# A change to a kernel

A Trainium2 kernel in Tile. Each change is traced through the code before it is run; then its result is given, and at the end why.

## The inputs

From the reference program:

~~~python
D_MODEL = 1024
BATCH = 1
SEQ = 256
DEPTH = 2
N_MEM = 256
D_MIX = D_MODEL
SB_HEADS = 8
SB_HEAD_DIM = (D_MIX // 2) // SB_HEADS
SB_WIDTH = SB_HEADS * SB_HEAD_DIM
SB_BLOCK = 128
RET_HEADS = 4
RET_HEAD_DIM = (D_MIX // 2) // RET_HEADS
RET_WIDTH = RET_HEADS * RET_HEAD_DIM
RET_CHUNK = 128
ROPE_BASE = 10000.0
IN_COLS = 3 * SB_WIDTH + 4 * RET_WIDTH
XA_HEADS = 4
XA_HEAD_DIM = D_MODEL // XA_HEADS
PEER_HEADS = 8
PEER_NKEYS = 128
PEER_N_EXPERTS = PEER_NKEYS * PEER_NKEYS
PEER_DQ = 256
PEER_TOPK = 16
PEER_CHUNK = 128
EPS = 1e-6
kernel_name = "hybrid_sb_retention_peer_trunk"
_drawn_inputs = setup_inputs
def setup_inputs(seed: int = 0) -> dict:
    key = jax.random.key(seed)
    ks = jax.random.split(key, 20)
    f32 = jnp.float32
    def nrm(k, shape, scale):
        return jax.random.normal(k, shape, f32) * scale
    def gain(k, shape):
        return 1.0 + 0.01 * jax.random.normal(k, shape, f32)
    L, D = DEPTH, D_MODEL
    return {
        "x": nrm(ks[0], (BATCH, SEQ, D), 1.0),
        "mem": nrm(ks[1], (BATCH, N_MEM, D), 1.0),
        "mix_norm": gain(ks[2], (L, D)),
        "w_in": nrm(ks[3], (L, D, IN_COLS), D ** -0.5),
        "sb_norm": gain(ks[4], (L, SB_WIDTH)),
        "ret_norm": gain(ks[5], (L, RET_WIDTH)),
        "w_out": nrm(ks[6], (L, D_MIX, D), 0.5 * D_MIX ** -0.5),
        "xa_norm": gain(ks[7], (L, D)),
        "mem_norm": gain(ks[8], (L, D)),
        "xa_wq": nrm(ks[9], (L, D, D), D ** -0.5),
        "xa_wkv": nrm(ks[10], (L, D, 2 * D), D ** -0.5),
        "xa_wo": nrm(ks[11], (L, D, D), 0.5 * D ** -0.5),
        "peer_norm": gain(ks[12], (L, D)),
        "peer_wq": nrm(ks[13], (L, D, PEER_HEADS * PEER_DQ), D ** -0.5),
        "peer_keys": nrm(ks[14], (L, PEER_HEADS, 2, PEER_NKEYS, PEER_DQ // 2), (PEER_DQ // 2) ** -0.5),
        "peer_u": nrm(ks[15], (L, PEER_N_EXPERTS, D), D ** -0.5),
        "peer_v": nrm(ks[16], (L, PEER_N_EXPERTS, D), 0.25),
        "final_norm": gain(ks[17], (D,)),
    }
def setup_inputs(seed=0):
    import zlib
    import numpy as np
    out = dict(_drawn_inputs(seed))
    spreads = {}
    factors = {'mix_norm': 3.189,
     'sb_norm': 4.095,
     'ret_norm': 5.113,
     'xa_norm': 8.0,
     'mem_norm': 8.0,
     'peer_norm': 2.868,
     'final_norm': 5.748}
    for name, (base, spread) in spreads.items():
        noise = np.random.default_rng([zlib.crc32(name.encode()), seed]).standard_normal(out[name].shape)
        drawn = base * np.exp(spread * noise) if base else spread * noise
        out[name] = __import__('jax').numpy.asarray(drawn.astype(out[name].dtype))
    for name, factor in factors.items():
        out[name] = (out[name] * factor).astype(out[name].dtype)
    return out
~~~

## The kernel

This version passes the check below. Parts that the changes do not touch are left out, as marked.

~~~python
import math
from collections import deque
from contextlib import ExitStack
import numpy as np
import concourse.bass as bass
import concourse.tile as tile
from concourse import mybir
F32 = mybir.dt.float32
F32R = mybir.dt.float32r
F16 = mybir.dt.float16
U32 = mybir.dt.uint32
AF = mybir.ActivationFunctionType
OP = mybir.AluOpType
AX = mybir.AxisListType
L, S, D, M = 2, 256, 1024, 256
KT = D // 128
SBH, SBD = 8, 64
RH, RD = 4, 128
XH, XD = 4, 256
# ... lines 20 to 27 stand in the diff
        self.units = units
        self.ahead = ahead
        self.raws = raws
        self.raw_pool = ctx.enter_context(tc.tile_pool(name="raw", bufs=raws))
        self.hl_pool = ctx.enter_context(tc.tile_pool(name="hl", bufs=ahead + 1))
        self.raw = {}
        self.hl = {}
        self.nl = self.np_ = self.n = 0
    def load(self, upto):
        while self.nl < min(upto, len(self.units)):
            r = self.raw_pool.tile([128, 1024], F32, name="raw")
            self.nc.sync.dma_start(r, self.units[self.nl])
            self.raw[self.nl] = r
            self.nl += 1
    def prep(self, upto):
        while self.np_ < min(upto, len(self.units)):
            self.load(self.np_ + 1)
            r = self.raw.pop(self.np_)
            hi = self.hl_pool.tile([128, 1024], F32R, name="hi")
            self.nc.scalar.copy(hi, r)
            lo = self.hl_pool.tile([128, 1024], F32R, name="lo")
            self.nc.vector.tensor_sub(lo, r, hi.bitcast(F32))
            self.hl[self.np_] = (hi, lo)
            self.np_ += 1
            self.load(self.np_ + self.raws)
    def get(self, held=0):
        self.load(self.raws)
        self.prep(self.n + self.ahead + 1 - held)
        r = self.hl.pop(self.n)
        self.n += 1
        return r
# ... lines 59 to 65 stand in the diff
                return
            if c is None:
                break
            credit -= c
        yield
class Side:
    def __init__(self):
        self.tasks = []
    def add(self, g):
        self.tasks.append(g)
        return g
    def later(self, g, n=1):
        def f():
            for _ in range(n):
                yield
            yield from g
        return self.add(f())
    def tick(self):
        for g in list(self.tasks):
            if next(g, self) is self:
                self.tasks.remove(g)
    def drain(self, *gs):
        while any(g in self.tasks for g in gs):
            self.tick()
def build(tc, ctx, a):
    nc = tc.nc
    V, A, G, T = nc.vector, nc.scalar, nc.gpsimd, nc.tensor
    ctx.enter_context(tc.manual_schedule())
    def pool(stack, name, bufs=1, **kw):
# ... lines 95 to 101 stand in the diff
        units += [a["w_in_a"][l, b, j] for b in (1, 2, 0, 3, 4) for j in range(4)]
        units += [a["wkv_b"][l, i] for i in range(8)]
        units += [a["w_out"][l, b, j] for b, j in split2]
        units += [a["wkv_a"][l, 0, j] for j in range(4)]
        units += [a["wq"][l, i] for i in range(8)]
        units += [a["wkv_a"][l, 1, j] for j in range(4)]
# ... lines 108 to 115 stand in the diff
    mm = pool(ctx, "mm", 4, space=PS)
    st = Stream(tc, ctx, units)
# ... lines 118 to 125 stand in the diff
    V.memset(warm, 0.0)
    A.copy(warm[:, 0:1], warm[:, 1:2])
    nc.scalar.dma_start(cm, a["c_main"])
    nc.scalar.dma_start(gains, a["gains"])
    for b in range(2):
        for tt in range(2):
            nc.sync.dma_start(x[:, tt, b * 512:b * 512 + 512], x_in[:, tt, b * 512:b * 512 + 512])
# ... lines 133 to 144 stand in the diff
            pend.pop(0)()
    def unit(f):
        hi, lo = st.get()
        f(hi, lo)
        flush()
        side.tick()
    def a_mm(src, j, ps, hi, lo):
        h3 = hi.rearrange("p (k n) -> p k n", k=2)
        l3 = lo.rearrange("p (k n) -> p k n", k=2)
        for kk in range(2):
            k = 2 * j + kk
            for tt in range(2):
                sh = src[:, k, tt * 128:(tt + 1) * 128]
                sl = src[:, k, 256 + tt * 128:256 + (tt + 1) * 128]
                T.matmul(ps[tt], sh, h3[:, kk], start=(k == 0), stop=False)
                T.matmul(ps[tt], sl, h3[:, kk], start=False, stop=False)
                T.matmul(ps[tt], sh, l3[:, kk], start=False, stop=(k == KT - 1))
    def a_block(src, evac):
        ps = [mm.tile([128, 512], F32, name="mm") for _ in range(2)]
        for j in range(4):
            unit(lambda hi, lo: a_mm(src, j, ps, hi, lo))
        for tt in range(2):
            pend.append(lambda tt=tt: evac(tt, ps[tt]))
    def a_blocks2(src, evac, ready):
        ps = [[mm.tile([128, 512], F32, name="mm") for _ in range(2)] for _ in range(2)]
# ... lines 170 to 178 left out
    def b_pair_halves(src, evac, mid):
        ps = mm.tile([128, 2, 256], F32, name="mm")
        ws = [st.get(), st.get(1)]
        for half in range(2):
            for i in range(2):
                h3, l3 = (w.rearrange("p (k n) -> p k n", k=KT) for w in ws[i])
                for k in range(4 * half, 4 * half + 4):
                    T.matmul(ps[:, i], h3[:, k], src[:, k, 0:256], start=(k == 0 and i == 0), stop=False,
                             skip_group_check=True)
                    T.matmul(ps[:, i], h3[:, k], src[:, k, 256:512], start=False, stop=False,
# ... lines 189 to 191 left out
                for k in range(4 * half, 4 * half + 4):
                    T.matmul(ps[:, i], l3[:, k], src[:, k, 0:256], start=False, stop=(k == KT - 1),
                             skip_group_check=True)
        pend.append(lambda: evac(0, ps))
        side.tick()
    def b_units(src, n, evac, first=0):
        for i in range(first, first + n):
            if i % 2 == 0:
                ps = mm.tile([128, 2, 256], F32, name="mm")
            def f(hi, lo):
                h3 = hi.rearrange("p (k n) -> p k n", k=KT)
                l3 = lo.rearrange("p (k n) -> p k n", k=KT)
                o = ps[:, i % 2]
                for k in range(KT):
                    T.matmul(o, h3[:, k], src[:, k, 0:256], start=(k == 0), stop=False)
                    T.matmul(o, h3[:, k], src[:, k, 256:512], start=False, stop=False)
                for k in range(KT):
                    T.matmul(o, l3[:, k], src[:, k, 0:256], start=False, stop=(k == KT - 1))
            unit(f)
            if i % 2:
                pend.append(lambda i=i, ps=ps: evac(i // 2, ps))
    def rstd_of(v, n):
        G.tensor_tensor(v, v, mhalf[:, 0:n], op=OP.pow)
    def split_g(src, dst, k0, gain, new_ps):
        ps = new_ps().rearrange("p (c t) -> p c t", c=2)
        for c in range(2):
            for tt in range(2):
                T.transpose(ps[:, c, tt * 128:tt * 128 + 128], src(tt, c), ident)
        for c in range(2):
            A.activation(dst[:, k0 + c, 0:256], ps[:, c], AF.Copy, scale=gain[:, c:c + 1])
        for c in range(2):
            V.scalar_tensor_tensor(dst[:, k0 + c, 256:512], ps[:, c], gain[:, c:c + 1],
                                   dst[:, k0 + c, 0:256].bitcast(F32), op0=OP.mult, op1=OP.subtract)
# ... lines 225 to 231 left out
    class Norm:
        def __init__(self, gain, dst, new_junk, new_ps):
            self.gain, self.dst, self.new_junk, self.new_ps = gain, dst, new_junk, new_ps
            self.ss = small.tile([128, 2, 2], F32, name="ss")
            self.r = small.tile([128, 2], F32, name="rstd")
        def squares(self, b, tts=(0, 1)):
            for tt in tts:
                A.activation(self.new_junk(), x[:, tt, b * 512:(b + 1) * 512], AF.Square,
                             accum_out=self.ss[:, tt, b:b + 1])
        def root(self, tts=slice(0, 2)):
            r_ = self.r[:, tts]
            V.tensor_add(r_, self.ss[:, tts, 0], self.ss[:, tts, 1])
            V.tensor_scalar(r_, r_, 1.0 / D, EPS, op0=OP.mult, op1=OP.add)
            rstd_of(r_, tts.stop - tts.start)
        def turn(self, b, squares=True):
            list(split_gs([x[:, tt, b * 512:(b + 1) * 512] for tt in range(2)], self.dst, 4 * b,
# ... lines 248 to 260 left out
    def normed_t(src, gain, dst, hn, new_ps):
        yield
        ss = small.tile([128, 2], F32, name="ss2")
        for tt in range(2):
            j = hn.tile([128, D], F32, name="hn")
            A.activation(j, src[:, tt], AF.Square, accum_out=ss[:, tt:tt + 1])
        yield
        V.tensor_scalar(ss, ss, 1.0 / D, EPS, op0=OP.mult, op1=OP.add)
# ... lines 269 to 271 left out
        for tt in range(2):
            h.append(hn.tile([128, D], F32, name="hn"))
            V.tensor_scalar(h[tt], src[:, tt], ss[:, tt:tt + 1], None, op0=OP.mult)
        yield
        yield
        for k0 in (0, 4):
            for _ in split_gs([h[tt][:, k0 * 128:] for tt in range(2)], dst, k0, gain[:, k0:k0 + 4], new_ps):
                yield
                yield
    nx = Norm(gains[:, 0, 0:8], hT, lambda: sp.tile([128, 512], F32, name="junk"), ps_of(mm, "mm"))
    nx.turn(0, False)
    b_pair_halves(hT, lambda i, ps: ev_kq(i, ps), nx.last_turn)
    c_sp.close()
    for l in range(L):
        c_mid, c_mix, c_ps = ExitStack(), ExitStack(), ExitStack()
        mid = pool(c_mid, "mid")
        mixp = pool(c_mix, "mixp", side="right")
        work = pool(c_mix, "work", 2, side="right")
# ... lines 290 to 294 left out
        m_in = a["mem"].rearrange("(a p) d -> p a d", p=128)
        g_mix, g_xa, g_mem, g_peer = (gains[:, l, 8 * i:8 * i + 8] for i in range(4))
        g_sb, g_ret = (gains[:, l, 32 + 4 * i:36 + 4 * i] for i in range(2))
        def load_task():
            for tt in range(2):
                nc.scalar.dma_start(memt[:, tt], m_in[:, tt])
                yield
            nc.scalar.dma_start(cx[:, 0:640], a["c_mix"][:, 0:640])
            yield
            for c in (640, 1408):
# ... lines 305 to 310 stand in the diff
        decay = cx[:, 640:].rearrange("p (h t) -> p h t", h=RH)
        nones = mixp.tile([128, 128], F32R, name="nones")
        ntri_r = mixp.tile([128, 128], F32R, name="ntri")
        memT = mid.tile([128, KT, 512], F32R, name="memT")
        oT = mid.tile([128, KT, 512], F32R, name="oT")
        rx = nx.r
        nrx = small.tile([128, 2], F32, name="nrx")
        rbc = mixp.tile([128, 256], F32, name="rbc")
        def rbc_task():
            ps = tp.tile([128, 512], F32, name="tp")
            for tt in range(2):
                T.transpose(ps[:, tt * 128:tt * 128 + 128], rx[:, tt:tt + 1].to_broadcast([128, 128]), ident)
            A.copy(rbc, ps[:, 0:256])
            V.tensor_scalar(nrx, rx, -1.0, None, op0=OP.mult)
            yield
        list(rbc_task())
        ksb = mixp.tile([128, 4, 256], F32, name="ksb")
        qz = mid.tile([128, 4, 2, 256], F32, name="b8")
        G.memset(qz[0:64, :, 1], 0.0)
        G.memset(qz[64:128, :, 0], 0.0)
        def ev_kq(i, ps):
            rb = rbc[:, None, :].to_broadcast([128, 2, 256])
            n = slice(i // 2 * 2, i // 2 * 2 + 2)
            if i % 2 == 0:
                V.tensor_tensor(ksb[:, n], ps, rb, op=OP.mult)
            else:
                for c in range(2):
                    V.scalar_tensor_tensor(qz[c * 64:c * 64 + 64, n, c], ps[c * 64:c * 64 + 64],
                                           SBD ** -0.5, rb[c * 64:c * 64 + 64], op0=OP.mult, op1=OP.mult)
                if i == 1:
                    t_sb.append(side.add(sb_task()))
# ... lines 342 to 344 left out
        def sb_task():
            am = []
            yield
            for gp in range(2):
                z = [att.tile([128, 512], F32, name="att") for _ in range(3)]
                for hh in range(4):
# ... lines 351 to 353 left out
                    T.matmul(z[hh // 2][:, (hh % 2) * 256:(hh % 2) * 256 + 256], kk[:, 0:128], qq,
                             start=(hh % 2 == 0), stop=False, skip_group_check=True)
                    T.matmul(z[2][:, hh * 128:hh * 128 + 128], kk[:, 128:256], qq[:, 128:256],
# ... lines 357 to 359 left out
                for i in range(3):
                    A.activation(e[:, i], z[i], AF.Abs)
                yield
                A.activation(e, e, AF.Exp, scale=-1.0)
                yield
                A.activation(e, e, AF.Ln, bias=1.0)
                yield
                for i in range(3):
                    V.scalar_tensor_tensor(e[:, i], z[i], 0.0, e[:, i], op0=OP.max, op1=OP.add)
# ... lines 369 to 371 left out
                mb = mask[:, None, :].to_broadcast([128, 4, 128])
                V.tensor_mul(e4[:, :, 0:128], e4[:, :, 0:128], mb)
                V.tensor_mul(e2, e2, mb)
                if not gp:
                    A.copy(ntri_r, ntri)
                    A.activation(nones, ntri, AF.Copy, scale=0.0, bias=-1.0)
                yield
                eh = work.tile([128, 3, 512], F32R, name="sbh", bufs=1)
                el = work.tile([128, 3, 512], F32R, name="sbl", bufs=1)
                A.copy(eh, e)
# ... lines 382 to 384 left out
                for part, last in ((eh, False), (el, True)):
                    p2 = part[:, 2].rearrange("p (h t) -> p h t", h=4)
                    for i in range(2):
                        T.matmul(z[i], ntri_r, part[:, i], start=False, stop=False, skip_group_check=True)
                        zz = z[i].rearrange("p (h t) -> p h t", h=2)
                        T.matmul(zz[:, :, 128:256], nones, p2[:, 2 * i:2 * i + 2], start=False, stop=last,
                                 skip_group_check=True)
                    T.matmul(z[2], ntri_r, part[:, 2], start=False, stop=last, skip_group_check=True)
                yield
                am.append(e)
                for i in range(2):
                    zz = z[i].rearrange("p (h t) -> p h t", h=2)
                    V.tensor_add(e4[:, 2 * i:2 * i + 2, 0:128], zz[:, :, 0:128],
                                 mneg[:, None, :].to_broadcast([128, 2, 128]))
                    A.activation(e4[:, 2 * i:2 * i + 2, 128:256], zz[:, :, 128:256], AF.Exp)
                V.tensor_add(e2, z[2].rearrange("p (h t) -> p h t", h=4),
                             mneg[:, None, :].to_broadcast([128, 4, 128]))
                if gp:
                    done.add("att")
                yield
                A.activation(e4[:, :, 0:128], e4[:, :, 0:128], AF.Exp)
                A.activation(e2, e2, AF.Exp)
                yield
            yield
            while not {"vsb", "rg"} <= done:
                yield
            pos, sqs = [], []
            for tt in range(2):
                po = mm.tile([128, 512], F32, name="mm")
                pos.append(po)
                for h in range(SBH):
# ... lines 416 to 419 left out
                    a0 = e[:, hh // 2, (hh % 2) * 256 + tt * 128:(hh % 2) * 256 + tt * 128 + 128]
                    T.matmul(o, a0, vv[:, 0], start=True, stop=(tt == 0))
                    if tt:
                        T.matmul(o, e[:, 2, hh * 128:hh * 128 + 128], vv[:, 1], start=False, stop=True)
                yield
            for tt in range(2):
                sq = work.tile([128, SBH, SBD], F32, name="w2", bufs=4)
                p3 = pos[tt].rearrange("p (h d) -> p h d", h=SBH)
                A.activation(sq, p3, AF.Square)
                r = small.tile([128, SBH], F32, name="r8")
                V.tensor_reduce(r, sq, axis=AX.X, op=OP.add)
                V.tensor_scalar(r, r, 1.0 / SBD, EPS, op0=OP.mult, op1=OP.add)
                rstd_of(r, SBH)
                sqs.append((sq, p3, r))
            yield
            for sq, p3, r in sqs:
                V.tensor_tensor(sq, p3, r[:, :, None].to_broadcast([128, SBH, SBD]), op=OP.mult)
            yield
            yield
            yield from split_gs([q[0].rearrange("p h d -> p (h d)") for q in sqs], oT, 0, g_sb, tp_)
# ... lines 440 to 492 left out
        def ret_task():
# ... lines 494 to 514 left out
            for tt in range(2):
                po = att.tile([128, 512], F32, name="att")
                pos.append(po)
                for h in range(RH):
                    o = po[:, h * 128:(h + 1) * 128]
                    c0 = (h % 2) * 256 + tt * 128
# ... lines 521 to 528 left out
            for tt in range(2):
                po = pos[tt]
                bs = small.tile([128, RH, 6], F32, name="bs")
                mv = small.tile([128, RH, 2], F32, name="mv")
# ... lines 533 to 536 left out
                rs = small.tile([128, RH], F32, name="rs4")
                V.tensor_scalar(rs, mv[:, :, 1], EPS, None, op0=OP.add)
                rstd_of(rs, RH)
                mvs.append((mv, rs))
                yield
            while "sg" not in done:
                yield
            for tt in range(2):
                mv, rs = mvs[tt]
                ro = work.tile([128, 512], F32, name="w2", bufs=4)
                for h in range(RH):
                    V.tensor_scalar(ro[:, h * 128:(h + 1) * 128], pos[tt][:, h * 128:(h + 1) * 128],
                                    mv[:, h, 0:1], rs[:, h:h + 1], op0=OP.subtract, op1=OP.mult)
                V.tensor_mul(ro, ro, sg[:, tt])
                ros.append(ro)
                yield
            yield
            yield from split_gs(ros, oT, 4, g_ret, tp_)
        t_mem = side.later(normed_t(memt, g_mem, memT, work, tp_), 2 + (l == 0))
        b_units(hT, 6, ev_kq, 2)
        flush()
        a_block(hT, ev_rot("q"))
        a_block(hT, ev_rot("k"))
        side.add(rot_t(0, "q"))
        def ev_v(dst, name):
            def ev(tt, ps):
                A.activation(dst[:, tt], ps, AF.Copy, scale=rx[:, tt:tt + 1])
                done.add(name)
            return ev
        a_block(hT, ev_v(vsb, "vsb"))
        side.add(rot_t(1, "k"))
        a_block(hT, ev_v(vr, "vr"))
        a_block(hT, ev_silu)
        kT = mid.tile([128, 8, 256], F32, name="kT")
        vx = mid.tile([128, 2, D], F32, name="vx")
        t_ret = side.add(ret_task())
        b_units(memT, 8, lambda i, ps: A.copy(kT[:, 2 * i:2 * i + 2], ps))
        flush()
        side.drain(*t_sb)
        w_ = work
        nx = Norm(g_xa, hT, lambda: w_.tile([128, 512], F32, name="w2", bufs=4),
                  ps_of(att, "att"))
        def w_out_ev(b, tt, ps):
            add_x(b, tt, ps)
            if tt:
                side.add(turn_task(nx, b))
# ... lines 583 to 585 left out
        a_blocks2(oT, w_out_ev, lambda j: side.drain(t_ret) if j == 2 else None)
        a_block(memT, lambda tt, ps: A.copy(vx[:, tt, 0:512], ps))
        c_mix.close()
        pin = pool(c_mix, "pin", side="right")
        c_xa = ExitStack()
        work = pool(c_xa, "xaw", 4, side="right")
        hTp = pin.tile([128, KT, 512], F32R, name="hTp")
        rx = small.tile([128, 2], F32, name="nrx")
        nrx = small.tile([128, 2], F32, name="nrx")
        V.tensor_scalar(rx, nx.r, XD ** -0.5, None, op0=OP.mult)
        V.tensor_scalar(nrx, nx.r, -XD ** -0.5, None, op0=OP.mult)
# ... lines 597 to 599 left out
        def xa_head(h):
            ps = att.tile([128, 2, 256], F32, name="att")
            for tt in range(2):
                for c in range(2):
                    T.matmul(ps[:, tt], xq[:, 2 * h + c, tt * 128:(tt + 1) * 128], kT[:, 2 * h + c],
                             start=(c == 0), stop=(c == 1))
            yield
            mx = small.tile([128, 2], F32, name="mx")
            nm = small.tile([128, 2], F32, name="nm")
            sm = small.tile([128, 2], F32, name="sm")
            p = work.tile([128, 2, 256], F32, name="p")
            V.tensor_reduce(mx, ps, axis=AX.X, op=OP.max)
            V.tensor_mul(nm, mx, nrx)
            for tt in range(2):
                A.activation(p[:, tt], ps[:, tt], AF.Exp, scale=rx[:, tt:tt + 1], bias=nm[:, tt:tt + 1],
                             accum_out=sm[:, tt:tt + 1])
            yield
            V.reciprocal(sm, sm)
            for tt in range(2):
                V.tensor_scalar(p[:, tt], p[:, tt], sm[:, tt:tt + 1], None, op0=OP.mult)
# ... lines 620 to 622 left out
            for mt in range(2):
                for tt in range(2):
                    T.transpose(ps[:, mt, tt], p[:, tt, mt * 128:(mt + 1) * 128], ident)
            A.copy(pT[:, h].rearrange("p a t -> p (a t)"), ps.rearrange("p a b t -> p (a b t)"))
            yield
            yield
            while not v_ok[h // 2]:
                yield
            ps = att.tile([128, 2, 256], F32, name="att")
            for c in range(2):
                n = 2 * h + c
                for mt in range(2):
                    T.matmul(ps[:, c], vx[:, mt, n * 128:(n + 1) * 128], pT[:, h, mt],
# ... lines 636 to 638 left out
            A.copy(hi, ps)
# ... lines 640 to 642 left out
        def ev_xq(i, ps):
            A.copy(xq[:, 2 * i:2 * i + 2], ps)
            heads.append(side.later(xa_head(i)))
        b_units(hT, 8, ev_xq)
        def ev_vx(tt, ps):
            A.copy(vx[:, tt, 512:], ps)
            v_ok[1] = tt == 1
        a_block(memT, ev_vx)
        flush()
        nx = Norm(g_peer, hTp, lambda: work.tile([128, 512], F32, name="p"),
                  ps_of(att, "att"))
        def wo_ev(b, tt, ps):
            add_x(b, tt, ps)
            if tt and b == 0:
                side.add(turn_task(nx, 0, False))
        a_blocks2(oT, wo_ev, lambda j: side.drain(heads[j]))
        b_pair_halves(hTp, lambda i, ps: ev_q(i, ps), nx.last_turn)
        c_xa.close()
        c_mid.close()
# ... lines 662 to 671 stand in the diff
        keys = pool(c_top, "keys")
        tv = keys.tile([128, 2, 16, TOPK], F32, name="tv")
        ti = keys.tile([128, 2, 16, TOPK], U32, name="ti")
        kt = keys.tile([128, 16, 128], F32, name="kt")
        iota16x = keys.tile([128, TOPK, TOPK], F16, name="iota16x")
        G.tensor_copy(iota16x, iota16[:, :, None].to_broadcast([128, TOPK, TOPK]))
        nc.scalar.dma_start(kt, a["keys"][l])
        rx = nx.r
        def h_task():
            yield
            for b in range(2):
                h = [pw.tile([128, 512], F32, name="hn") for _ in range(2)]
                for tt in range(2):
                    V.tensor_scalar(h[tt], x[:, tt, b * 512:(b + 1) * 512], rx[:, tt:tt + 1], None, op0=OP.mult)
                yield
                yield
                yield from split_gs(h, hT, 4 * b, g_peer[:, 4 * b:4 * b + 4], ps_of(gps, "gps"))
        t_h = side.add(h_task())
        def top16(src, n, vals, ixs):
            V.max(vals[:, 0:8], src)
            V.max_index(ixs[:, 0:8], vals[:, 0:8], src)
            s2 = pw.tile([128, n], F32, name=f"mr{n}")
# ... lines 694 to 886 stand in the diff
                for st_, mv_, first in ((h_, hi, True), (l_, hi, False), (h_, lo, False)):
# ... lines 888 to 897 stand in the diff
        for i in range(126):
            if i % 2 == 0:
                w_load(i // 2 + 2)
# ... lines 901 to 914 stand in the diff
            orow = a["out"].rearrange("(a p) d -> p a d", p=128)
        w = tw.pop(63)
        last = [st.get(), st.get(1)]
        xg = {}
        for dd in range(2):
            for tt in range(2):
                for c in range(2):
                    v_mm(126 + c, w, *last[c], (dd,), (tt,))
                if dd and not tt and l + 1 < L:
                    nx.turn(0, False)
                add_x(dd, tt, out[tt][dd])
                if l + 1 == L:
                    xg[dd, tt] = new_t()
                    nx.squares(dd, (tt,))
                    V.tensor_mul(xg[dd, tt], x[:, tt, dd * 512:(dd + 1) * 512], gf[dd])
                    if dd:
                        nx.root(slice(tt, tt + 1))
        if l + 1 == L:
            for tt in range(2):
                for b in range(2):
                    o = xg[b, tt]
                    if b:
                        A.activation(o, o, AF.Copy, scale=nx.r[:, tt:tt + 1])
                    else:
                        V.tensor_scalar(o, o, nx.r[:, tt:tt + 1], None, op0=OP.mult)
                    (nc.sync, nc.scalar)[b].dma_start(orow[:, tt, b * 512:b * 512 + 512], o)
        else:
            b_pair_halves(hT, lambda i, ps: ev_kq(i, ps), nx.last_turn)
        c_g1.close()
        c_g0.close()
        c_pe.close()
# ... lines 946 to 955 stand in the diff
    mix[:, 128:256] = valid
    mix[:, 256:384] = np.where(valid, 0.0, NEG)
    inv = np.float32(10000.0) ** (-np.arange(0, RD, 2, dtype=np.float32) / np.float32(RD))
    ang = np.arange(S, dtype=np.float32)[:, None] * inv.astype(np.float32)[None, :]
    mix[:, 384:512] = np.cos(ang).reshape(2, 128, 64).transpose(1, 0, 2).reshape(128, 128)
    mix[:, 512:640] = np.sin(ang).reshape(2, 128, 64).transpose(1, 0, 2).reshape(128, 128)
    lg = np.log1p(-np.power(2.0, -5.0 - np.arange(RH)))
    t = np.arange(S)
    dec = np.zeros((128, RH, 384))
    for h in range(RH):
        d0 = t[None, :] - p[:, None]
        dec[:, h, 0:256] = np.where(d0 >= 0, np.exp(d0 * lg[h]), 0.0) * RD ** -0.5
        dec[:, h, 256:384] = dec[:, h, 0:128]
    mix[:, 640:] = dec.reshape(128, -1)
    return {"c_main": main, "c_mix": mix}
def _lay(i):
    c = np.ascontiguousarray
    f = {k: np.asarray(v) for k, v in i.items()}
    def b_lay(w):
        n = w.shape[2] // 128
        return c(w.reshape(L, KT, 128, n, 128).transpose(0, 3, 2, 1, 4)).reshape(L, n, 128, 1024)
    def a_lay(w):
        n = w.shape[2] // 512
        return c(w.reshape(L, 4, 2, 128, n, 512).transpose(0, 4, 1, 3, 2, 5)).reshape(L, n, 4, 128, 1024)
    w = f["w_in"]
    o = {
        "x": c(f["x"].reshape(S, D)), "mem": c(f["mem"].reshape(M, D)),
        "w_in_b": b_lay(np.concatenate([w[:, :, i:i + 256] for i in (512, 0, 768, 256)], axis=2)),
# ... lines 984 to 990 left out
        "keys": c(f["peer_keys"].reshape(L, 16, 128, 128).transpose(0, 3, 1, 2)),
        "u": c(f["peer_u"].reshape(L, 128, 128, KT, 128).transpose(0, 1, 4, 3, 2)).reshape(L, 128, 128, 1024),
        "v": c(f["peer_v"]).reshape(L, 128, 128, 1024),
    }
    g = np.concatenate([f[n].reshape(L, -1, 128) for n in
                        ("mix_norm", "xa_norm", "mem_norm", "peer_norm", "sb_norm", "ret_norm")], axis=1)
# ... lines 997 to 1000 left out
def kernel(**inputs):
    import concourse.bacc as bacc
    from concourse.bass_utils import run_bass_kernel_spmd
# ... lines 1004 to 1012 left out
~~~

## The check

Each version is built for the chip and then run in the instruction-level simulator with its race detector on. The run must end, and the outputs must be finite and agree with the reference within bounds. A version can fail by a data race, a semaphore race, a deadlock, NaN or inf, wrong values, a read of memory that it has not written, or a refusal by the build. The simulator fills memory that was never written with NaN and refuses most reads of bytes that still belong to an earlier tile. Tile gives a tile its slot at its first write; tiles of one tag take their slots in the order in which the code first writes them, while other ready work may be reordered; a deadlock over slots is found when the kernel is built.

## Change 1, to the kernel above

~~~diff
--- before.py
+++ after.py
@@ -20,8 +20,8 @@
 PH, NK, TOPK = 8, 128, 16
 EPS = 1e-6
 NEG = -1e30
-RATE = 1.12, 1.6
-GS = 2.0 ** 14
+RATE = 1.6
+GROUPS = 4
 class Stream:
     def __init__(self, tc, ctx, units, raws=3, ahead=2):
         self.nc = tc.nc
@@ -59,7 +59,7 @@
 def paced(g, rate):
     credit = 0.0
     while True:
-        credit += rate[0]
+        credit += rate
         while credit > 0:
             c = next(g, g)
             if c is g:
@@ -95,7 +95,6 @@
         return stack.enter_context(tc.tile_pool(name=name, bufs=bufs, **kw))
     PS = bass.MemoryType.PSUM
     units = []
-    v_at = []
     for l in range(L):
         split2 = [(b, j) for h in range(2) for b in range(2) for j in (2 * h, 2 * h + 1)]
         units += [a["w_in_b"][l, i] for i in range(8)]
@@ -108,8 +107,7 @@
         units += [a["wo"][l, b, j] for b, j in split2]
         units += [a["pq"][l, i] for i in range(16)]
         units += [a["u"][l, i] for i in range(128)]
-        v_at.append(len(units))
-        units += [None] * 128
+        units += [a["v"][l, i] for i in range(128)]
     const = pool(ctx, "const")
     small = pool(ctx, "small", 4)
     dram = pool(ctx, "dram", space=bass.MemoryType.DRAM)
@@ -118,8 +116,9 @@
     side = Side()
     x = const.tile([128, 2, D], F32)
     x_in = a["x"].rearrange("(a p) d -> p a d", p=128)
-    cm = const.tile([128, 256 + 16], F32)
+    cm = const.tile([128, 256 + 16 + 4], F32)
     gains = const.tile([128, L, 40], F32)
+    SYNC = mybir.DependencyInfo(mybir.DependencyClass.Sync, mybir.DependencyReason.DATA)
     c_sp = ExitStack()
     sp = pool(c_sp, "start", 2, side="right")
     warm = sp.tile([128, 2], F32, name="junk")
@@ -133,12 +132,14 @@
         if b == 0:
             st.load(1)
     ident = cm[:, 0:128]
-    iota = cm[:, 128:256]
     iota16 = cm[:, 256:272]
+    pcol = cm[:, 272:273]
     mhalf = const.tile([128, 8], F32)
     G.memset(mhalf, -0.5)
     hT = const.tile([128, KT, 512], F32R)
-    tdr = dram.tile([64, 128, 512], F32)
+    zeros = const.tile([128, 128], F32)
+    G.memset(zeros, 0.0)
+    gd = [[dram.tile([NK * NK * 128, 1], F32, name=f"gd{l}{tt}") for tt in range(2)] for l in range(L)]
     pend = []
     def flush():
         while pend:
@@ -305,6 +306,13 @@
                 nc.scalar.dma_start(cx[:, c:c + 768], a["c_mix"][:, c:c + 768])
                 yield
         side.add(load_task())
+        def zero_task():
+            for tt in range(2):
+                g_ = gd[l][tt].rearrange("(n p q t) o -> n p q (t o)", p=128, q=4, t=128)
+                for n in range(32):
+                    nc.sync.dma_start(g_[n], zeros[:, None].to_broadcast([128, 4, 128]))
+                    yield
+        side.later(zero_task(), 4)
         ntri, mask, mneg = (cx[:, i * 128:(i + 1) * 128] for i in range(3))
         cos = cx[:, 384:512].rearrange("p (a d) -> p a d", a=2)
         sin = cx[:, 512:640].rearrange("p (a d) -> p a d", a=2)
@@ -662,10 +670,6 @@
         c_ps.close()
         c_pe, c_g0, c_top, c_g1, c_ps = (ExitStack() for _ in range(5))
         pe = pool(c_pe, "pe", 2)
-        slot = pe.tile([128, 2, 4, 128], F16, name="slot")
-        iota_x = pe.tile([128, 128, 4], F16, name="slot")
-        G.tensor_copy(iota_x, iota[:, :, None].to_broadcast([128, 128, 4]))
-        gt = {}
         sps = pool(c_ps, "sps", 2, space=PS)
         gps = pool(c_ps, "gps", 2, space=PS)
         pw = pool(c_top, "pw", 2)
@@ -694,193 +698,134 @@
             V.match_replace(s2, vals[:, 0:8], src, NEG)
             V.max(vals[:, 8:16], s2)
             V.max_index(ixs[:, 8:16], vals[:, 8:16], s2)
-        queue = [deque(), deque()]
         qts = deque()
+        sc = {}
         def stage1(g, qT):
             ps = sps.tile([128, 2, 128], F32, name="sps")
             for tt in range(2):
                 T.matmul(ps[:, tt], qT[:, tt * 128:(tt + 1) * 128], kt[:, g], start=True, stop=True)
-            s = pw.tile([128, 2, 128], F32, name="s", bufs=14)
-            A.copy(s, ps)
-            for tt in range(2):
-                queue[tt].append(lambda tt=tt: top16(s[:, tt], 128, tv[:, tt, g], ti[:, tt, g]))
+            sc[g] = pw.tile([128, 2, 128], F32, name="s", bufs=14)
+            A.copy(sc[g], ps)
         def ev_q(i, ps):
             q2 = pw.tile([128, 2, 256], F32, name="q2")
             A.copy(q2, ps)
             for c in range(2):
                 qts.append((2 * i + c, q2[:, c]))
-        cands = {}
-        def cand(tt, h):
-            if h >= PH or (tt, h) in cands:
-                return
-            cd = pw.tile([128, TOPK, TOPK], F32, name="cd", bufs=3)
-            G.tensor_tensor(cd, tv[:, tt, 2 * h][:, :, None].to_broadcast([128, TOPK, TOPK]),
-                            tv[:, tt, 2 * h + 1][:, None, :].to_broadcast([128, TOPK, TOPK]), op=OP.add)
-            cands[tt, h] = cd
-        def select(tt):
-            bv = keys.tile([128, PH, TOPK], F32, name="bv", bufs=2)
-            bp = keys.tile([128, PH, TOPK], U32, name="bp", bufs=2)
-            cand(tt, 0)
-            cand(tt, 1)
-            yield 0
-            for h in range(PH):
-                cand(tt, h + 2)
-                top16(cands[tt, h].rearrange("p a b -> p (a b)"), 256, bv[:, h], bp[:, h])
-                yield 1.7
-            gs = keys.tile([128, 4, PH, TOPK], F32, name="gs", bufs=2)
-            be = keys.tile([128, PH, TOPK], F32, name="be", bufs=2)
-            V.tensor_tensor(be, bv, bv[:, :, 0:1].to_broadcast([128, PH, TOPK]), op=OP.subtract)
-            A.activation(be, be, AF.Exp, scale=rx[:, tt:tt + 1])
-            pf = keys.tile([128, 2, PH, TOPK], F16, name="pf", bufs=2)
+        bv = keys.tile([128, 2, PH, TOPK], F32, name="bv")
+        bp = keys.tile([128, 2, PH, TOPK], U32, name="bp")
+        HG = PH // GROUPS
+        SH = [128, 2, HG, TOPK]
+        SH4 = [128, HG, TOPK, TOPK]
+        late = [[], []]
+        def gates(hs):
+            gv = pe.tile(SH, F32, name="gv", bufs=GROUPS)
+            gi = pe.tile(SH, U32, name="gi", bufs=GROUPS)
+            b_ = bv[:, :, hs]
+            V.tensor_tensor(gv, b_, b_[:, :, :, 0:1].to_broadcast(SH), op=OP.subtract)
+            for tt in range(2):
+                A.activation(gv[:, tt], gv[:, tt], AF.Exp, scale=rx[:, tt:tt + 1])
+            tih = ti.rearrange("p a (h w) c -> p a h w c", w=2)
+            ex = keys.tile([128, 2, 2, HG, TOPK], F32, name="ex", bufs=2)
+            pf = keys.tile([128, 2, 2, HG, TOPK], F16, name="pf", bufs=2)
+            tx = [[keys.tile(SH4, F16, name="tx", bufs=4) for _ in range(2)] for _ in range(2)]
             for w in range(2):
-                pi = keys.tile([128, PH, TOPK], U32, name="pi", bufs=2)
+                for tt in range(2):
+                    A.copy(tx[w][tt], tih[:, tt, hs, w][:, :, :, None].to_broadcast(SH4))
+                pi = keys.tile(SH, U32, name="pi", bufs=2)
                 if w == 0:
-                    V.tensor_scalar(pi, bp, 4, None, op0=OP.logical_shift_right)
+                    V.tensor_scalar(pi, bp[:, :, hs], 4, None, op0=OP.logical_shift_right)
                 else:
-                    V.tensor_scalar(pi, bp, 15, None, op0=OP.bitwise_and)
+                    V.tensor_scalar(pi, bp[:, :, hs], 15, None, op0=OP.bitwise_and)
                 V.tensor_copy(pf[:, w], pi)
-            yield 1.0
-            yield None
-            s8 = small.tile([128, PH], F32, name="r8")
-            V.tensor_reduce(s8, be, axis=AX.X, op=OP.add)
-            V.reciprocal(s8, s8)
-            V.tensor_scalar(s8, s8, GS, None, op0=OP.mult)
-            V.tensor_tensor(be, be, s8[:, :, None].to_broadcast([128, PH, TOPK]), op=OP.mult)
-            g16 = keys.tile([128, PH, TOPK], F16, name="g16")
-            V.tensor_copy(g16, be)
-            V.tensor_copy(gs[:, 2], g16)
-            V.tensor_sub(gs[:, 3], be, gs[:, 2])
-            yield 1.2
-            tih = ti[:, tt].rearrange("p (h w) c -> p h w c", w=2)
+            yield 0.8
             for w in range(2):
-                for hf in range(2):
-                    hs = slice(4 * hf, 4 * hf + 4)
-                    tx = keys.tile([128, 4, TOPK, TOPK], F16, name="tx", bufs=2)
-                    A.copy(tx, tih[:, hs, w][:, :, :, None].to_broadcast([128, 4, TOPK, TOPK]))
-                    eq = keys.tile([128, 4, TOPK, TOPK], F16, name="eq", bufs=2)
-                    V.tensor_tensor(eq, iota16x[:, None].to_broadcast([128, 4, TOPK, TOPK]),
-                                    pf[:, w, hs, None, :].to_broadcast([128, 4, TOPK, TOPK]), op=OP.is_equal)
-                    yield 0.6
-                    V.tensor_mul(eq, eq, tx)
-                    yield 0.6
+                for tt in range(2):
+                    eq = keys.tile(SH4, F16, name="eq", bufs=2)
+                    V.tensor_tensor(eq, iota16x[:, None].to_broadcast(SH4),
+                                    pf[:, w, tt, :, None, :].to_broadcast(SH4), op=OP.is_equal)
+                    V.tensor_mul(eq, eq, tx[w][tt])
+                    yield 0.7
                     V.tensor_add(eq[:, :, 0:8], eq[:, :, 0:8], eq[:, :, 8:16])
-                    V.tensor_reduce(gs[:, w, hs], eq[:, :, 0:8].rearrange("p h c s -> p h s c"), axis=AX.X, op=OP.add)
-                    yield 0.9
-            yield None
-            ps = sps.tile([128, 4, 128], F32, name="sps")
-            for w in range(4):
-                T.transpose(ps[:, w], gs[:, w].rearrange("p h c -> p (h c)"), ident)
-            yield None
-            A.copy(slot[:, tt], ps)
-            yield 0
-        def q_task():
-            n = 0
-            while n < 32:
-                if qts:
-                    for _ in range(2):
+                    V.tensor_reduce(ex[:, w, tt], eq[:, :, 0:8].rearrange("p h c s -> p h s c"), axis=AX.X, op=OP.add)
+                    yield 0.8
+            s4 = small.tile([128, 2, HG], F32, name="s4")
+            V.tensor_reduce(s4, gv, axis=AX.X, op=OP.add)
+            V.reciprocal(s4, s4)
+            V.tensor_tensor(gv, gv, s4[:, :, :, None].to_broadcast(SH), op=OP.mult)
+            V.scalar_tensor_tensor(ex[:, 0], ex[:, 0], float(NK), ex[:, 1], op0=OP.mult, op1=OP.add)
+            V.tensor_scalar(gi, ex[:, 0], 128.0, pcol, op0=OP.mult, op1=OP.add)
+            for h in range(HG):
+                now = [[], []]
+                for c in range(TOPK):
+                    for tt in range(2):
+                        i_ = G.indirect_dma_start(
+                            gd[l][tt], bass.IndirectOffsetOnAxis(ap=gi[:, tt, h, c:c + 1], axis=0),
+                            gv[:, tt, h, c:c + 1], None, compute_op=OP.add).ins
+                        for j_ in now[tt]:
+                            tc.declare_no_dep(i_, j_, reason="one head's experts differ")
+                        if c == 0:
+                            for j_ in late[tt]:
+                                tc.add_manual_dep(i_, j_.name, SYNC, reason="the sums of an earlier head")
+                        now[tt].append(i_)
+                late[:] = now
+            yield 0.8
+        def peer_task():
+            for g in range(GROUPS):
+                hs = range(HG * g, HG * g + HG)
+                for k in range(2 * HG * g, 2 * HG * g + 2 * HG):
+                    while k not in sc:
+                        if qts:
+                            stage1(*qts.popleft())
+                        else:
+                            yield None
+                    for tt in range(2):
+                        top16(sc[k][:, tt], 128, tv[:, tt, k], ti[:, tt, k])
+                        yield 1.6
+                    while len(qts) > 2:
                         stage1(*qts.popleft())
-                qn = queue[0] if len(queue[0]) >= len(queue[1]) or n >= 24 and queue[0] else queue[1]
-                if qn:
-                    qn.popleft()()
-                    n += 1
-                    yield 1.05
-                else:
-                    yield None
-        def g_build():
-            prev = deque()
-            def products():
-                tt, a0, b0, c0 = prev.popleft()
-                ps = gps.tile([128, 4, 128], F32, name="gps")
-                for i in range(4):
-                    for w in range(2):
-                        T.matmul(ps[:, i], a0[:, 1, :, i], b0[:, w, :, i], start=(w == 0), stop=(w == 1))
-                pend.append(lambda: A.activation(gt[tt][:, :, c0:c0 + 4].rearrange("p i t -> p t i"), ps,
-                                                 AF.Copy, scale=1.0 / GS))
-            for t4 in range(64):
-                tt, c0 = t4 // 32, t4 % 32 * 4
-                c_ = slice(c0, c0 + 4)
-                a1 = pe.tile([128, 2, 128, 4], F16, name="oh2")
-                V.tensor_tensor(a1, iota_x[:, None].to_broadcast([128, 2, 128, 4]),
-                                slot[:, tt, 0:2, None, c_].to_broadcast([128, 2, 128, 4]), op=OP.is_equal)
-                yield 0.6
-                b1 = pe.tile([128, 2, 128, 4], F16, name="oh1")
-                V.tensor_tensor(b1, a1[:, 0:1].to_broadcast([128, 2, 128, 4]),
-                                slot[:, tt, 2:4, None, c_].to_broadcast([128, 2, 128, 4]), op=OP.mult)
-                yield 0.6
-                if prev:
-                    products()
-                prev.append((tt, a1, b1, c0))
-            yield None
-            products()
-        direct = []
-        order = []
-        def peer_task():
-            yield from q_task()
-            yield from select(0)
-            yield from select(1)
-            gt[0] = pool(c_g0, "gp0", side="right").tile([128, 128, 128], F32, name="gt0")
-            c_top.close()
-            gt[1] = pool(c_g1, "gp1").tile([128, 128, 128], F32, name="gt1")
-            rate[0] = RATE[1]
-            yield from g_build()
-            yield None
-            yield None
-            direct.append(True)
-        rate = [RATE[0]]
-        t_p = side.add(paced(peer_task(), rate))
+                for h in hs:
+                    for tt in range(2):
+                        cd = pw.tile([128, TOPK, TOPK], F32, name="cd")
+                        V.tensor_tensor(cd, tv[:, tt, 2 * h][:, :, None].to_broadcast([128, TOPK, TOPK]),
+                                        tv[:, tt, 2 * h + 1][:, None, :].to_broadcast([128, TOPK, TOPK]), op=OP.add)
+                        top16(cd.rearrange("p a b -> p (a b)"), 256, bv[:, tt, h], bp[:, tt, h])
+                        yield 2.6
+                yield from gates(slice(hs.start, hs.stop))
+        t_p = side.add(paced(peer_task(), RATE))
         b_units(hTp, 14, ev_q, 2)
         flush()
         side.drain(t_h)
         c_mix.close()
+        act = [pool(c_g0, "act0", side="right").tile([128, 32, 2, 256], F32, name="act0"), None]
         def ev_u(i, ps):
-            if not direct:
-                t = pe.tile([128, 512], F32, name="tt_")
-                A.activation(t, ps.rearrange("p a t -> p (a t)"), AF.Gelu)
-                nc.sync.dma_start(tdr[i], t)
-                order.append(i)
-                return
-            if direct == [True]:
-                direct.append(i)
-                late = list(range(i, 64))
-                es = late + [j for j in range(64) if j < i]
-                order[:] = es
-                for n, j in enumerate(es):
-                    for c in range(2):
-                        units[v_at[l] + 2 * n + c] = a["v"][l, 2 * j + c]
-            t = pe.tile([128, 2, 256], F32, name="tt_")
-            A.activation(t, ps, AF.Gelu)
-            for tt in range(2):
-                g_ = gt[tt][:, 2 * i:2 * i + 2]
-                V.tensor_mul(g_, g_, t[:, :, tt * 128:(tt + 1) * 128])
-        b_units(hT, 128, ev_u)
-        assert not t_p in side.tasks
-        i_dir = direct[1]
+            A.activation(act[i // 32][:, i % 32], ps, AF.Gelu)
+        def to_last():
+            side.drain(t_p)
+            c_top.close()
+            act[1] = pool(c_g1, "act1").tile([128, 32, 2, 256], F32, name="act1")
+        b_units(hT, 64, ev_u)
+        flush()
+        to_last()
+        b_units(hT, 64, ev_u, 64)
         tw = {}
         def w_load(n):
-            if n < 64 and order[n] < i_dir:
-                t = pe.tile([128, 2, 256], F32, name="tt_")
-                nc.scalar.dma_start(t.rearrange("p a t -> p (a t)"), tdr[order[n]])
-                tw[n] = t
+            if n < 64:
+                tw[n] = gw = pe.tile([128, 2, 256], F32, name="gw")
+                for tt in range(2):
+                    g_ = gd[l][tt].rearrange("(n c p t) o -> n p c (t o)", c=2, p=128, t=128)
+                    i_ = nc.sync.dma_start(gw[:, :, tt * 128:tt * 128 + 128], g_[n]).ins
+                    if n == 0:
+                        for j_ in late[tt]:
+                            tc.add_manual_dep(i_, j_.name, SYNC, reason="all gates")
         def w_prep(n):
-            if n >= 64:
-                return
-            i = order[n]
-            wh = pe.tile([128, 2, 256], F32R, name="oh1")
-            wl = pe.tile([128, 2, 256], F32R, name="oh2")
-            if i < i_dir:
-                t = tw.pop(n)
-                for tt in range(2):
-                    tv_ = t[:, :, tt * 128:(tt + 1) * 128]
-                    V.tensor_mul(tv_, tv_, gt[tt][:, 2 * i:2 * i + 2])
-                A.copy(wh, t)
-                V.tensor_sub(wl, t, wh.bitcast(F32))
-            else:
-                for tt in range(2):
-                    g_ = gt[tt][:, 2 * i:2 * i + 2]
-                    c_ = slice(tt * 128, tt * 128 + 128)
-                    A.copy(wh[:, :, c_], g_)
-                    V.tensor_sub(wl[:, :, c_], g_, wh[:, :, c_].bitcast(F32))
-            tw[n] = (wh, wl)
+            if n < 64:
+                gw = tw.pop(n)
+                V.tensor_mul(gw, gw, act[n // 32][:, n % 32])
+                wh = pe.tile([128, 2, 256], F32R, name="wh")
+                wl = pe.tile([128, 2, 256], F32R, name="wl")
+                A.copy(wh, gw)
+                V.tensor_sub(wl, gw, wh.bitcast(F32))
+                tw[n] = (wh, wl)
         def v_mm(i, w, hi, lo, dds=(0, 1), tts=(0, 1)):
             for tt in tts:
                 h_, l_ = (z[:, i % 2, tt * 128:(tt + 1) * 128] for z in w)
@@ -888,10 +833,10 @@
                     for dd in dds:
                         T.matmul(out[tt][dd], st_, mv_[:, dd * 512:(dd + 1) * 512],
                                  start=(i == 0 and first), stop=(i == 127 and mv_ is lo))
+        flush()
         w_load(0)
         w_load(1)
         w_prep(0)
-        flush()
         c_ps.close()
         ops = pool(c_ps, "ops", space=PS)
         out = [[ops.tile([128, 512], F32, name=f"out{tt}{dd}") for dd in range(2)] for tt in range(2)]
@@ -901,14 +846,14 @@
                 w_prep(i // 2 + 1)
                 w = tw.pop(i // 2)
             unit(lambda hi, lo: v_mm(i, w, hi, lo))
-        names = iter(("tt_", "tt_", "oh1", "oh2"))
+        names = iter(("gw", "gw", "wh", "wl"))
         def new_t():
             return pe.tile([128, 512], F32, name=next(names))
         if l + 1 < L:
             nx = Norm(gains[:, l + 1, 0:8], hT, new_t, ps_of(mm, "mm"))
         else:
             nx = Norm(None, None, ps_of(mm, "mm"), None)
-            gf = [pe.tile([128, 512], F32, name="slot") for b in range(2)]
+            gf = [hT.bitcast(F32)[:, b] for b in range(2)]
             for b in range(2):
                 row = a["final_norm"][b * 512:(b + 1) * 512]
                 nc.scalar.dma_start(gf[b], bass.AP(tensor=row.tensor, offset=row.offset, ap=[[0, 128], [1, 512]]))
@@ -946,10 +891,10 @@
         c_ps.close()
 def _consts():
     p = np.arange(128)
-    main = np.zeros((128, 272), np.float32)
+    main = np.zeros((128, 276), np.float32)
     main[:, 0:128] = np.eye(128)
-    main[:, 128:256] = p[None]
     main[:, 256:272] = np.arange(16)[None]
+    main[:, 272] = p
     mix = np.zeros((128, 384 + 256 + 1536), np.float32)
     mix[:, 0:128] = -1.0 * (p[:, None] >= p[None, :])
     valid = p[None, :] > p[:, None]
~~~

### Trace

1. The diff, hunk by hunk.
 - `RATE` becomes 1.6, `GROUPS = 4` is added and `GS` goes. `paced` takes a plain number.
 - `units` holds the `v` rows from the start, and `v_at` goes.
 - `cm` grows to 276 columns; `iota` gives way to `pcol`. `zeros` [128,128] and four DRAM tiles `gd{l}{tt}` [2097152,1] replace `tdr`. `SYNC` is added.
 - `zero_task` clears both `gd` tiles of a layer with 64 DMAs on sync.
 - `slot`, `iota_x` and `gt` go from `pe`.
 - `queue`, `cand`, `select`, `q_task` and `g_build` give way to `sc`, `bv`, `bp`, `gates` and a new `peer_task`. New tags are `gv`, `gi`, `ex`, `pf`, `tx`, `pi`, `eq`, `s4`. Indirect accumulating DMAs go into `gd`.
 - `act0` and `act1` [128,32,2,256] replace `gt0` and `gt1`. `w_load` and `w_prep` use tags `gw`, `wh`, `wl`; `flush()` moves before them.
 - The tail's names change, `gf` moves into `hT`, and `_consts` follows.

2. Constants. `main[:, 272] = p` fills `pcol`, and the array is 276 wide like `cm`. Columns 128:256 have lost their reader `iota`. These agree.

3. Zeroing. The view `(n p q t)` with p=128, q=4, t=128 has 65,536 elements per n, and 32 of them make 2,097,152. The source is [128,4,128], the same shape. `zeros` has its memset beforehand. Full coverage.

4. Indices. `ex0*128 + ex1` is at most 16,383; times 128 plus p it is at most 2,097,151, below 2^24 and inside `gd`. The Trainium skill's Vector engine page says integer results are exact only below 2^24, so `gi` is exact.

5. Does removing dependencies within one head lose an addition? One token's 16 candidates in one head are 16 different (row, column) key pairs, and p separates tokens, so addresses within a head differ. Two heads may choose the same expert: the c = 0 DMA of each `tt` has a SYNC dependency on all 16 of the previous head, and the later c's are issued behind that wait on the same Pool queue. The wait is on completion, which is what accumulating DMAs need. The reader, `w_load(0)`, waits on both `late` lists, and the other loads follow on sync.

6. Space at the peak, in bytes. `const`: x 8192, cm 1104, gains 320, mhalf 32, hT 16384, zeros 512: 26,544. Stream: 3·4096 + 3·2·4096 = 36,864. `act0` and `act1`: 131,072. `pe`: gv 1024, gi 1024, gw, wh, wl 4096 each: 14,336. Total 208,816 plus `small`, about 2 KB, against about 212,800. The old `pe` was 16,384 with two `gt` of 65,536, so the new peak is lower by 2048 − 512 − 32 (`cm`, padded) − 128 (`s4`) = 1376 bytes. It fits. `act0` opens on the right after `c_mix.close()`, and `act1` on the left after `c_top.close()`, so the stacks nest.

7. Who empties `qts`, and how many `q2` tiles does it keep alive? `ev_q` writes `q2 = pw.tile([128, 2, 256], F32, name="q2")`, and `pw` has 2 bufs. The matmuls of `stage1` are its only readers. The old `q_task` popped two entries on every step. The new one pops only in the loop over `k`: `while k not in sc` and `while len(qts) > 2`. The loops over `h in hs` and `gates` pop nothing.

8. Run the ticks. `unit` does `flush()` and then `side.tick()`; credit rises by 1.6 a tick.
 - u2: `ev_q(0)`, entries 0,1. `stage1(0)`, one `top16`, credit 0. u3: the second half.
 - u4: `ev_q(1)`, entries 1,2,3; entry 1 is popped. k=1 runs in u4 and u5.
 - u6: `ev_q(2)`; 2 and 3 popped, 4,5 left. u8: `ev_q(3)`; 4 and 5 popped, 6,7 left. k=3 ends at u9.
 - u10: `ev_q(4)`; 6 and 7 popped, 8,9 left. The `h` loop begins: `yield 2.6`, credit −1.0.
 - u11: credit 0.6, second candidate, −2.0. u12: `ev_q(5)`, entries 8–11, credit −0.4. u13: 1.2, third candidate, −1.4.
 - u14: `ev_q(6)`, entries 8–13. The `q2` of i = 4, 5 and 6 are now all unread, with two slots.

9. Can the third write proceed? `A.copy(q2, ps)` of i=6 needs the slot of i=4, released only after `stage1(8)` and `stage1(9)`. Those are written after the rest of group 0: four candidates cost 10.4 and `gates` 0.8 + 4·1.5 + 0.8 = 7.6, 18 in all or over 11 ticks from u10, thus about u21; k=4 must then finish both `top16` before the pop, about u23.

10. What stands between on the engines? At u14 `st.get()` has prepared through u16 (`self.n + self.ahead + 1`). The `hi` of later units comes from `self.nc.scalar.copy(hi, r)`, on ACT behind the blocked copy. The Trainium skill's PSUM page states that ScalarE queues are strict FIFO. PE needs those units' `hi` before it reaches `stage1(8)`, and `tc.manual_schedule()` holds the written order. So ACT waits for PE's `stage1(8)`, and PE waits for ACT's `hi` copy: a cycle. Could a side drain put `stage1(8)` earlier? `side.drain(t_h)` stands after u15 and after `flush()`, already past `ev_q(6)`. No.

11. Remaining places. `act[i // 32]` covers i = 0..31 before `to_last()` and 32..63 after, with a flush between. `w_prep` indexes the same way. `gf` uses `hT` after the last `u` unit of the last layer. No further fault appears there.

12. Weighing. Index arithmetic, DMA ordering and space hold. The finding is the two-slot `q2` tag, written a third time while `qts` still holds the first; with the written order kept, this cycle is certain and should be met at build. The forecast is a deadlock over slots; the reserve is that a scheduler allowed to move `stage1(8)` forward would escape it.

Verdict before the run: it deadlocks (chance of passing: 17 in 100).

### Result

The version deadlocked.

~~~text
DeadlockException: Deadlock detected!
Tile q2_3080 (needed by I-3081, InstTensorCopy from kernel.py::711) is waiting for a slot of tag 'q2' (without tag= or offset=, a tile's tag is its name) of pool 'pw' (bufs=2); all of that tag's slots are held by q2_2911, q2_3009.
Tile raw_3094 (needed by I-3095, InstDMACopy from kernel.py::39) is waiting for a slot of tag 'raw' (without tag= or offset=, a tile's tag is its name) of pool 'raw' (bufs=3); all of that tag's slots are held by raw_2983, raw_3015, raw_3054.
If the tiles on a line above must be live at the same time, raise bufs= for their tag or give some of them another tag.
  line 954, in kernel: with tile.TileContext(nc) as tc, ExitStack() as ctx:
~~~

## Trying a fix

Steps 7 to 10 found this. The message's q2_3080 is the third write that step 9 follows, and q2_2911 and q2_3009 hold the two slots. The raw_3094 line shows the stalled weight stream. `stage1` must follow each `ev_q`, independently of `peer_task`'s pace.

~~~diff
--- before.py
+++ after.py
@@ -712,4 +712,6 @@
             for c in range(2):
                 qts.append((2 * i + c, q2[:, c]))
+            while len(qts) > 2:
+                stage1(*qts.popleft())
         bv = keys.tile([128, 2, PH, TOPK], F32, name="bv")
         bp = keys.tile([128, 2, PH, TOPK], U32, name="bp")
@@ -782,6 +784,4 @@
                         top16(sc[k][:, tt], 128, tv[:, tt, k], ti[:, tt, k])
                         yield 1.6
-                    while len(qts) > 2:
-                        stage1(*qts.popleft())
                 for h in hs:
                     for tt in range(2):
~~~

Each `ev_q` now leaves only its own two entries, so both readers of a `q2` are written before its slot is asked for again. `ev_q` can issue `stage1` for k = 0 to 13, exactly the 14 slots of `s`; 14 and 15 wait for `peer_task`. No tile grows. The remaining risk is a fault the build stop hid: the never simulated accumulating DMAs, whose removed dependencies or completion counts could race. Chance of passing: 77 in 100.

The patched version was refused by the build.

~~~text
DOES NOT COMPILE: [INTERNAL_ERROR] [NCC_INLA001] Unhandled exception with message: === BIR verification failed ===
Reason: Instruction output is consumed by FP32r matmult I-143 but is not rounded to FP32r
Instruction: I-22175
Opcode: DMACopy
Instruction Source: (DMACopy: I-22175)Source Kernel "kernel:"File "kernel.py",line 859
Output index: 0
Argument AP:
Access Pattern: [[4096,128],[1,512]]
Offset: 0
Memory Location: {hT_93}@SB<0,26176>(128x16384)#Internal DebugInfo: <hT_93||[128, 8, 512]>
[cut]
~~~

### A second try, on top of the first

The first fault is gone: the slots no longer deadlock, and another fault that it hid now shows. The message names a DMACopy, I-22175, at line 859, whose output is `hT_93`, 512 elements per partition at a row of 4096, offset 0. That is the `final_norm` load into `gf[0]`, because the change set `gf = [hT.bitcast(F32)[:, b] for b in range(2)]`. `hT` is an F32R tile that matmul I-143 consumes, and the bitcast hides nothing: a plain DMA does not round to FP32r. `gf[1]` has the same slip; the other printed bitcasts of F32R tiles are reads. The repair needs 4096 bytes in a tile that no FP32r matmul reads. Step 6 leaves too little for new tiles, so `act[0]` serves: F32, written by ScalarE, read only by `w_prep`, whose last use of it precedes this line. The message's tail is cut.

~~~diff
--- before.py
+++ after.py
@@ -854,5 +854,5 @@
         else:
             nx = Norm(None, None, ps_of(mm, "mm"), None)
-            gf = [hT.bitcast(F32)[:, b] for b in range(2)]
+            gf = [act[0][:, b].rearrange("p a t -> p (a t)") for b in range(2)]
             for b in range(2):
                 row = a["final_norm"][b * 512:(b + 1) * 512]
~~~

Entries 0 and 1 of `act[0]` are plain F32, 512 contiguous elements each, and were last read by `w_prep(0)` and `w_prep(1)`, long before this load. `c_g0` closes only after the last `V.tensor_mul` with `gf`. No space is added and `hT` loses its unrounded writer. What remains is the simulator's first look at the accumulating DMAs into `gd`: their ordering, with edges removed and added by hand, could still race. Chance of passing: 77 in 100.

The patched version passed the check.

The patched version passed, so both edits hold together under the check; it was not run on a chip. The first run showed the slot deadlock gone, and the second that `act[0]` is accepted for `gf`. It cures both faults and keeps the change; the removed pop loop had become needless. It takes most of the choice of `stage1`'s place from `peer_task`, which still pops an entry when the key that it needs is not in `sc`. No hunk of the change is proven alone, and the check asked for no other mending.

## Why change 1 failed

Deciding rule for the deadlock, from the code and the first message: where `tc.manual_schedule()` keeps the written order, the third tile of a two-slot tag needs an earlier one's last reader written ahead of whatever waits for it. Before the change `q_task` popped two entries at every step while the keys were being served, and `select` began only after all of them.

A second fault lay behind it, which step 11 passed over. Here the build's verifier asks that `hT`, which an FP32r matmul consumes, be rounded to FP32r by the DMA that writes it. It applies this to the memory location and not to the moment: the matmul it names has a far lower number than the DMA, and the last `u` unit, whose matmuls are the last to read `hT` in that layer, is written before the load. A `bitcast(F32)` on the destination leaves the location the same. Before the change the gains went into F32 tiles of tag `slot` in `pe`, which were not F32R tiles. `act[0]` is F32 and is read by `V.tensor_mul`, so it gives them such a place again.

On a chip. The build stops while the instructions are being ordered, so no program exists and nothing reaches a chip.

The trace in hindsight. The verdict was right, and by the real cause. Steps 7 to 10 decided it and hold. Step 1 is wrong in two details on which nothing rests: `pf`, `tx`, `pi` and `eq` are not new tags, since the old `select` already used them in `keys`, and the old `gt0` and `gt1` lay in the pools `gp0` and `gp1`, not in `pe`.

Step 11 missed a real fault. It asked when `gf` uses `hT` and found that time free, but the build refused the unrounded write into an F32R tile at any time. Its "No further fault appears there" is refuted.

Step 10 relied on `tc.manual_schedule()` keeping the written order, whose body is not printed, and step 12 kept a reserve over it; the result settles that the order was not rearranged to escape. The `gd` ordering of step 5 and the space count of step 6 were first put through the whole check in the patched version, and it raised nothing against them.

To carry over. When a consumer becomes a paced task with long stretches that pop nothing, count how many tiles the producer writes during the longest stretch against that tag's `bufs`, and check whether the late readers sit behind work that the blocked write's own engine must feed. When a tile is reused through a bitcast, check its writers against the dtype its matmuls need as well as its free time.
